# Column range of the padded depthwise convolution and SiLU in the SSD group loop

A Trainium2 kernel in Tile, reviewed for correctness before it was run.

## The reference

~~~python
import math
import jax, jax.numpy as jnp
from jax import lax
import numpy as np
D_MODEL = 1024
BATCH = 1
SEQ = 128
DEPTH = 1
DEC_BATCH = 1
DEC_SEQ = 1024
PAST_LEN = 128
GRID_W = 64
F_WIDTH = D_MODEL
F_GROUPS = 4
F_GROUP_W = F_WIDTH // F_GROUPS
D_INNER = 2 * D_MODEL
SSD_HEAD_DIM = 64
SSD_HEADS = D_INNER // SSD_HEAD_DIM
SSD_GROUPS = 8
D_STATE = 128
CONV_K = 3
CONV_DIM = D_INNER + 2 * SSD_GROUPS * D_STATE
CHUNK = 128
EPS = 1e-6
IN_WIDTH = 2 * F_WIDTH + D_INNER + CONV_DIM + 2 * SSD_HEADS + 2 * D_MODEL
kernel_name = "hybrid_fnet_ssd_prefix_diffusion_step"
def rmsnorm(x, w):
    xf = x.astype(jnp.float32)
    y = xf * lax.rsqrt(jnp.mean(xf * xf, axis=-1, keepdims=True) + EPS)
    return y.astype(x.dtype) * w
def grouped_rmsnorm(x, w, groups):
    shp = x.shape
    xf = x.astype(jnp.float32).reshape(shp[:-1] + (groups, shp[-1] // groups))
    y = xf * lax.rsqrt(jnp.mean(xf * xf, axis=-1, keepdims=True) + EPS)
    return y.reshape(shp).astype(x.dtype) * w
def centred_dwconv(u, w, b):
    out = lax.conv_general_dilated(
        u, w[:, None, :].astype(u.dtype), window_strides=(1,),
        padding=[(CONV_K // 2, CONV_K // 2)],
        dimension_numbers=("NWC", "WIO", "NWC"),
        feature_group_count=u.shape[-1])
    return out + b
def fourier_mix(u, on_grid):
    bt, L, _ = u.shape
    uf = u.astype(jnp.float32)
    if on_grid:
        rows = L // GRID_W
        uf = uf.reshape(bt, rows, GRID_W, F_GROUPS, F_GROUP_W)
        axes = (1, 2, 4)
    else:
        uf = uf.reshape(bt, L, F_GROUPS, F_GROUP_W)
        axes = (1, 3)
    out = jnp.fft.fftn(uf, axes=axes, norm="ortho").real
    return out.reshape(bt, L, F_WIDTH).astype(u.dtype)
def ssd_scan(x, dt, a, b_mat, c_mat, init_state):
    bt, L, H, P = x.shape
    G, N = b_mat.shape[-2], b_mat.shape[-1]
    R = H // G
    nc = L // CHUNK
    xf = x.astype(jnp.float32)
    dtf = dt.astype(jnp.float32)
    xdt = (xf * dtf[..., None]).reshape(bt, nc, CHUNK, G, R, P)
    bc = b_mat.astype(jnp.float32).reshape(bt, nc, CHUNK, G, N)
    cc = c_mat.astype(jnp.float32).reshape(bt, nc, CHUNK, G, N)
    da = (dtf * a.astype(jnp.float32)).reshape(bt, nc, CHUNK, G, R).transpose(0, 3, 4, 1, 2)
    acs = jnp.cumsum(da, axis=-1)
    seg = acs[..., :, None] - acs[..., None, :]
    tri = jnp.tril(jnp.ones((CHUNK, CHUNK), dtype=bool))
    lmat = jnp.exp(jnp.where(tri, seg, -jnp.inf))
    y_diag = jnp.einsum("bclgn,bcsgn,bgrcls,bcsgrp->bclgrp", cc, bc, lmat, xdt)
    decay_states = jnp.exp(acs[..., -1:] - acs)
    chunk_states = jnp.einsum("bcsgn,bgrcs,bcsgrp->bcgrpn", bc, decay_states, xdt)
    chunk_decay = jnp.exp(acs[..., -1])
    def step(s, inp):
        cs, cd = inp
        return s * cd[..., None, None] + cs, s
    s0 = init_state.astype(jnp.float32).reshape(bt, G, R, P, N)
    final, states_in = lax.scan(step, s0, (jnp.moveaxis(chunk_states, 1, 0), jnp.moveaxis(chunk_decay, 3, 0)))
    states_in = jnp.moveaxis(states_in, 0, 1)
    y_off = jnp.einsum("bclgn,bcgrpn,bgrcl->bclgrp", cc, states_in, jnp.exp(acs))
    y = (y_diag + y_off).reshape(bt, L, H, P).astype(x.dtype)
    return y, final.reshape(bt, H, P, N)
def bidir_ssd(xs, dt_f, dt_b, a_f, a_b, b_mat, c_mat, init_f, init_b):
    flip = lambda t: jnp.flip(t, axis=1)
    y_f, s_f = ssd_scan(xs, dt_f, a_f, b_mat, c_mat, init_f)
    y_b, s_b = ssd_scan(flip(xs), flip(dt_b), a_b, flip(b_mat), flip(c_mat), init_b)
    return y_f + flip(y_b), s_f, s_b
def trunk_layer(x, cond, init_f, init_b, on_grid, ada_w, ada_b, pre_w, post_w, w_in, conv_w, conv_b,
                dtb_f, dtb_b, alog_f, alog_b, d_skip, ssd_norm_w, fnet_w, w_branch_f, w_branch_s, w_out):
    bt, L, _ = x.shape
    ada = jax.nn.silu(cond) @ ada_w + ada_b
    shift, scale, gate = jnp.split(ada[:, None, :], 3, axis=-1)
    h = rmsnorm(x, pre_w) * (1.0 + scale) + shift
    p = h @ w_in
    cuts = np.cumsum([F_WIDTH, F_WIDTH, D_INNER, CONV_DIM, SSD_HEADS, SSD_HEADS, D_MODEL])
    u_f, g_f, z, xbc, dt_f, dt_b, mg_f, mg_s = jnp.split(p, cuts, axis=-1)
    f_out = ((fourier_mix(u_f, on_grid) @ fnet_w) * jax.nn.silu(g_f)) @ w_branch_f
    xbc = jax.nn.silu(centred_dwconv(xbc, conv_w, conv_b))
    xs, b_mat, c_mat = jnp.split(xbc, [D_INNER, D_INNER + SSD_GROUPS * D_STATE], axis=-1)
    xs = xs.reshape(bt, L, SSD_HEADS, SSD_HEAD_DIM)
    b_mat = b_mat.reshape(bt, L, SSD_GROUPS, D_STATE)
    c_mat = c_mat.reshape(bt, L, SSD_GROUPS, D_STATE)
    dtf = jax.nn.softplus(dt_f.astype(jnp.float32) + dtb_f)
    dtb = jax.nn.softplus(dt_b.astype(jnp.float32) + dtb_b)
    a_f = -jnp.exp(alog_f.astype(jnp.float32))
    a_b = -jnp.exp(alog_b.astype(jnp.float32))
    y, s_f, s_b = bidir_ssd(xs, dtf, dtb, a_f, a_b, b_mat, c_mat, init_f, init_b)
    y = (y + xs * d_skip[:, None]).reshape(bt, L, D_INNER)
    y = grouped_rmsnorm(y * jax.nn.silu(z), ssd_norm_w, SSD_GROUPS)
    s_out = y @ w_branch_s
    merged = jax.nn.sigmoid(mg_f) * f_out + jax.nn.sigmoid(mg_s) * s_out
    o = merged @ w_out
    return x + gate * rmsnorm(o, post_w), s_f, s_b
def setup_inputs(seed: int = 0) -> dict:
    key = jax.random.key(seed)
    ks = jax.random.split(key, 26)
    nrm = lambda k, shape, s: jax.random.normal(k, shape, jnp.float32) * s
    def dt_bias(k):
        u = jax.random.uniform(k, (DEPTH, SSD_HEADS), jnp.float32)
        dt0 = jnp.exp(u * (math.log(0.1) - math.log(0.001)) + math.log(0.001))
        return dt0 + jnp.log(-jnp.expm1(-dt0))
    st_shape = (DEC_BATCH, DEPTH, SSD_HEADS, SSD_HEAD_DIM, D_STATE)
    return {
        "x_prompt": nrm(ks[0], (BATCH, SEQ, D_MODEL), 1.0),
        "x_sample": nrm(ks[1], (DEC_BATCH, DEC_SEQ, D_MODEL), 1.0),
        "c": nrm(ks[2], (DEC_BATCH, D_MODEL), 1.0),
        "state_ssd_fwd": nrm(ks[3], st_shape, 0.05),
        "state_ssd_bwd": nrm(ks[4], st_shape, 0.05),
        "c_ctx": nrm(ks[5], (D_MODEL,), 1.0),
        "ada_w": nrm(ks[6], (DEPTH, D_MODEL, 3 * D_MODEL), 0.5 * D_MODEL ** -0.5),
        "ada_b": nrm(ks[7], (DEPTH, 3 * D_MODEL), 0.02),
        "pre_norm_w": 1.0 + nrm(ks[8], (DEPTH, D_MODEL), 0.1),
        "post_norm_w": 1.0 + nrm(ks[9], (DEPTH, D_MODEL), 0.1),
        "w_in": nrm(ks[10], (DEPTH, D_MODEL, IN_WIDTH), D_MODEL ** -0.5),
        "conv_w": nrm(ks[11], (DEPTH, CONV_K, CONV_DIM), CONV_K ** -0.5),
        "conv_b": nrm(ks[12], (DEPTH, CONV_DIM), 0.02),
        "dt_bias_fwd": dt_bias(ks[13]),
        "dt_bias_bwd": dt_bias(ks[14]),
        "a_log_fwd": jnp.log(jax.random.uniform(ks[15], (DEPTH, SSD_HEADS), jnp.float32, 1.0, 16.0)),
        "a_log_bwd": jnp.log(jax.random.uniform(ks[16], (DEPTH, SSD_HEADS), jnp.float32, 1.0, 16.0)),
        "d_skip": 1.0 + nrm(ks[17], (DEPTH, SSD_HEADS), 0.1),
        "ssd_norm_w": 1.0 + nrm(ks[18], (DEPTH, D_INNER), 0.1),
        "fnet_w": nrm(ks[19], (DEPTH, F_WIDTH, F_WIDTH), F_WIDTH ** -0.5),
        "w_branch_f": nrm(ks[20], (DEPTH, F_WIDTH, D_MODEL), F_WIDTH ** -0.5),
        "w_branch_s": nrm(ks[21], (DEPTH, D_INNER, D_MODEL), D_INNER ** -0.5),
        "w_out": nrm(ks[22], (DEPTH, D_MODEL, D_MODEL), D_MODEL ** -0.5),
    }
def reference(x_prompt, x_sample, c, state_ssd_fwd, state_ssd_bwd, c_ctx, ada_w, ada_b, pre_norm_w,
              post_norm_w, w_in, conv_w, conv_b, dt_bias_fwd, dt_bias_bwd, a_log_fwd, a_log_bwd, d_skip,
              ssd_norm_w, fnet_w, w_branch_f, w_branch_s, w_out):
    ctx_cond = c_ctx[None, :]
    zero_state = jnp.zeros((x_prompt.shape[0], SSD_HEADS, SSD_HEAD_DIM, D_STATE), jnp.float32)
    xp = x_prompt
    xl = x_sample
    new_f = []
    new_b = []
    for i in range(DEPTH):
        lw = (ada_w[i], ada_b[i], pre_norm_w[i], post_norm_w[i], w_in[i], conv_w[i], conv_b[i],
              dt_bias_fwd[i], dt_bias_bwd[i], a_log_fwd[i], a_log_bwd[i], d_skip[i], ssd_norm_w[i],
              fnet_w[i], w_branch_f[i], w_branch_s[i], w_out[i])
        xp, sf, sb = trunk_layer(xp, ctx_cond, zero_state, zero_state, False, *lw)
        new_f.append(sf)
        new_b.append(sb)
        xl, _, _ = trunk_layer(xl, c, state_ssd_fwd[:, i], state_ssd_bwd[:, i], True, *lw)
    new_state_ssd_fwd = jnp.stack(new_f, axis=1)
    new_state_ssd_bwd = jnp.stack(new_b, axis=1)
    return (xp, xl, new_state_ssd_fwd, new_state_ssd_bwd)
_drawn_inputs = setup_inputs
def setup_inputs(seed=0):
    import zlib
    import numpy as np
    out = dict(_drawn_inputs(seed))
    spreads = {}
    factors = {}
    for name, (base, spread) in spreads.items():
        noise = np.random.default_rng([zlib.crc32(name.encode()), seed]).standard_normal(out[name].shape)
        drawn = base * np.exp(spread * noise) if base else spread * noise
        out[name] = __import__('jax').numpy.asarray(drawn.astype(out[name].dtype))
    for name, factor in factors.items():
        out[name] = (out[name] * factor).astype(out[name].dtype)
    return out
~~~

## The kernel before

This version read memory that it had not written, or went out of bounds:

~~~text
RuntimeError: Attempt to read data for sbuf tensor xs00_2257 (id: 178) accessed memory that's potentially conflicting with
  - yt3_1878 (line 316, id: 157)
~~~

~~~python
import math
from contextlib import ExitStack
import numpy as np
import concourse.bass as bass
import concourse.tile as tile
from concourse import mybir
from concourse.masks import make_identity
from concourse._compat import with_exitstack
F32 = mybir.dt.float32
F32R = mybir.dt.float32r
AF = mybir.ActivationFunctionType
ALU = mybir.AluOpType
PSUM = bass.MemoryType.PSUM
DRAM = bass.MemoryType.DRAM
P = 128
DM = 1024
LC, LL = 128, 1024
T = LC + LL
KT = DM // P
TH = 384
NG = 8
EPS = 1e-6
NCH = T // P
GATES = (2, 3, 3, 3, 3, 3, 2, 3)
HR = 9
FH = HR * 64
EW = LC + FH
PADW = T + 3
U0, GF0, Z0, XS0, B0, C0, DT0, MF0, MS0 = 0, 8, 16, 32, 48, 56, 64, 65, 73
def col(c):
    return 1 if c == 0 else 2 + c * P
@with_exitstack
def tile_step(ctx, tc, a, o, dbg=None):
    nc = tc.nc
    V, S, G, PE = nc.vector, nc.scalar, nc.gpsimd, nc.tensor
    dbg = dbg or {}
    def f32(ap):
        return ap.bitcast(F32)
    def act(out, in_, func, bias=0.0, scale=1.0, **kw):
        S.activation(out, in_, func, bias=bias, scale=scale, **kw)
    def stt(out, in0, scalar, in1, op0, op1):
        V.scalar_tensor_tensor(out, in0, scalar, in1, op0=op0, op1=op1)
    def tt(out, in0, in1, op):
        V.tensor_tensor(out, in0, in1, op=op)
    def ts(out, in0, s1, op0, s2=None, op1=None):
        if s2 is None:
            V.tensor_scalar(out, in0, s1, None, op0=op0)
        else:
            V.tensor_scalar(out, in0, s1, s2, op0=op0, op1=op1)
    def split(hi, lo, src):
        S.copy(hi, src)
        tt(lo, src, f32(hi), ALU.subtract)
    def rsqrt(out, in_, bias, scale):
        act(out, in_, AF.Ln, bias=bias, scale=scale)
        act(out, out, AF.Exp, scale=-0.5)
    def mm3(ps, lhs, rhs, first, last):
        PE.matmul(ps, lhs[0], rhs[0], start=first, stop=False)
        PE.matmul(ps, lhs[0], rhs[1], start=False, stop=False)
        PE.matmul(ps, lhs[1], rhs[0], start=False, stop=last)
    def pool(name, bufs=1, **kw):
        return tc.tile_pool(name=name, bufs=bufs, reuse_waits="tile", **kw)
    cp = ctx.enter_context(pool("cp"))
    wp = ctx.enter_context(pool("wp", 2))
    bigA = ctx.enter_context(pool("bigA", 8))
    dp = ctx.enter_context(tc.tile_pool(name="dp", bufs=1, space=DRAM))
    psum = ExitStack()
    pm = psum.enter_context(pool("pm", 3, space=PSUM))
    pg = psum.enter_context(pool("pg", 5, space=PSUM))
    right = ExitStack()
    gq = right.enter_context(pool("gq", 6, side="right"))
    def gt_(name, n=TH + 1):
        return gq.tile([P, TH + 2], F32, tag="gt", name=name)[:, 0:n]
    def gps(name):
        return pg.tile([P, 512], F32, tag="g", name=name)
    d_acs = dp.tile([NCH, 64, P], F32, name="d_acs")
    d_dec = dp.tile([64, 8], F32, name="d_dec")
    d_eo = dp.tile([9, P, EW], F32, name="d_eo")
    d_gf = dp.tile([8, P, T], F32, name="d_gf")
    d_mf = dp.tile([8, P, T], F32, name="d_mf")
    d_ms = dp.tile([8, P, T], F32, name="d_ms")
    d_y = dp.tile([16, P, T], F32, name="d_y")
    d_acc = dp.tile([8, P, T], F32, name="d_acc")
    d_gp = dp.tile([2, DM], F32, name="d_gp")
    ident = cp.tile([P, P], F32, name="ident")
    make_identity(nc, ident)
    ones = cp.tile([P, P], F32, name="ones")
    V.memset(ones, 1.0)
    onesr = cp.tile([P, P], F32R, name="onesr")
    V.tensor_copy(onesr, ones)
    eps1 = cp.tile([P, 1], F32, name="eps1")
    V.memset(eps1, EPS)
    eps4 = cp.tile([P, 1], F32, name="eps4")
    V.memset(eps4, 4 * EPS)
    conv = cp.tile([P, 32, 4], F32, name="conv")
    dcol = cp.tile([P, 16], F32, name="dcol")
    nwcol = cp.tile([P, 16], F32, name="nwcol")
    kwN = cp.tile([P, NCH, P], F32, name="kwN")
    decB = cp.tile([P, 64, 8], F32, name="decB")
    def load_w(src, name):
        wl = wp.tile([P, 8, P], F32R, tag="wl", name=f"wl_{name}")
        wh = wp.tile([P, 8, P], F32R, tag="wh", name=f"wh_{name}")
        wr = wp.tile([P, 8, P], F32, tag="wr", name=f"wr_{name}")
        nc.sync.dma_start(wr, src)
        split(wh, wl, wr)
        return wh, wl
    def kmm(ps, w, rhs, k, sl):
        mm3(ps, (w[0][:, k, :], w[1][:, k, :]), (rhs[k][:, 0, sl], rhs[k][:, 1, sl]), k == 0, k == KT - 1)
    def gemm(src, rhs, name, pl=None):
        w = load_w(src, name)
        for t in range(3):
            ps = (pl or pm).tile([P, 512], F32, tag="mm", name=f"mm_{name}_{t}")
            for k in range(KT):
                kmm(ps[:, :TH], w, rhs, k, slice(t * TH, (t + 1) * TH))
            yield t, ps[:, :TH]
    def gemm_k(ws, rhs, pss, ahead=None):
        for k in range(KT):
            if ahead:
                ahead(k)
            for w, p3 in zip(ws, pss):
                for t in range(3):
                    kmm(p3[t][:, :TH], w, rhs, k, slice(t * TH, (t + 1) * TH))
        return [[(t, p3[t][:, :TH]) for t in range(3)] for p3 in pss]
    hT = [bigA.tile([P, 2, T], F32R, tag="A", name=f"hT{k}") for k in range(KT)]
    sc = cp.tile([P, KT, 32], F32, name="sc")
    with pool("sp") as sp:
        cT = sp.tile([P, KT, 2], F32, name="cT")
        nc.sync.dma_start(cT, a["condT"])
        adab = sp.tile([P, 2, KT, 2], F32, name="adab")
        nc.sync.dma_start(adab, a["adab"])
        prew = sp.tile([P, KT, 2], F32, name="prew")
        nc.sync.dma_start(prew, a["prew"])
        xt = []
        for k in range(KT):
            x = sp.tile([P, T], F32, tag="xt", name=f"xt{k}", bufs=8)
            nc.sync.dma_start(x, a["xT"][:, k])
            xt.append(x)
        u = sp.tile([P, KT, 2], F32, name="u")
        ts(u, cT, 0.5, ALU.mult)
        th = sp.tile([P, KT, 2], F32, name="th")
        act(th, u, AF.Tanh)
        V.memset(sc, 0.0)
        stt(sc[:, :, 0:2], th, 1.0, u, ALU.add, ALU.mult)
        ts(adab[:, 1], adab[:, 1], 1.0, ALU.add)
        ps_s = [gps(f"ps_s{t}") for t in range(3)]
        for k in range(0, KT, 2):
            sq = [sp.tile([P, T], F32, tag="sq", name=f"sq{k + i}", bufs=3) for i in range(2)]
            for i in range(2):
                act(sq[i], xt[k + i], AF.Square)
            tt(sq[0], sq[0], sq[1], ALU.add)
            for t in range(3):
                PE.matmul(ps_s[t][:, :TH], ones, sq[0][:, t * TH : (t + 1) * TH], start=k == 0, stop=k == KT - 2)
        rstd = sp.tile([P, T], F32, name="rstd")
        for t in range(3):
            rsqrt(rstd[:, t * TH : (t + 1) * TH], ps_s[t][:, :TH], eps1, 1.0 / DM)
        first = [load_w(a["w_in"][U0 + j], f"u0{j}") for j in range(2)]
        aw = []
        for j in range(KT):
            w = sp.tile([P, KT, 2, P], F32, tag="aw", name=f"aw{j}", bufs=4)
            nc.sync.dma_start(w, a["ada_ss"][j])
            aw.append(w)
        nc.sync.dma_start(conv, a["convc"])
        nc.sync.dma_start(dcol, a["dcol"])
        nc.sync.dma_start(nwcol, a["nwcol"])
        V.tensor_scalar(conv, conv, 0.5, None, op0=ALU.mult)
        def modulated(j):
            ps = gps(f"ps_a{j}")
            for k in range(4):
                for q in range(4):
                    kk = k + 4 * (q // 2)
                    PE.matmul(ps[q * 32 : q * 32 + 32, 0:P], sc[:, kk, :], aw[j][:, kk, q % 2, :],
                              start=k == 0, stop=k == 3, tile_position=(0, q * 32))
            arow = sp.tile([P, P], F32, tag="arow", name=f"arow{j}", bufs=2)
            V.tensor_copy(arow, ps[:, 0:P])
            ps = gps(f"ps_t{j}")
            PE.transpose(ps[:, 0:P], arow, ident)
            col_ = sp.tile([P, 2, 2], F32, tag="col", name=f"col{j}", bufs=2)
            tv = ps[:, 0:P].rearrange("p (h q m) -> p h q m", h=2, q=2)
            tt(col_, tv[:, 0, :, 0:2], adab[:, :, j, :], ALU.add)
            tt(col_, tv[:, 1, :, 0:2], col_, ALU.add)
            tt(col_[:, 1], col_[:, 1], prew[:, j, :], ALU.mult)
            tt(xt[j], xt[j], rstd, ALU.mult)
            for (i, c0, c1) in ((0, 0, LC), (1, LC, T)):
                ts(xt[j][:, c0:c1], xt[j][:, c0:c1], col_[:, 1, i : i + 1], ALU.mult, col_[:, 0, i : i + 1], ALU.add)
            split(hT[j][:, 0, :], hT[j][:, 1, :], xt[j])
        pss = [[pm.tile([P, 512], F32, tag="mm", name=f"mm_u00_{t}") for t in range(3)],
               [gps(f"mm_u01_{t}") for t in range(3)]]
        u0 = gemm_k(first, hT, pss, modulated)
    def dt_phase(fp):
        dtc = cp.tile([64, 3], F32, name="dtc")
        nc.sync.dma_start(dtc, a["dtc"])
        tot = cp.tile([64, NCH], F32, name="tot")
        dec = cp.tile([64, 8], F32, name="dec")
        act(dtc[:, 2:3], dtc[:, 1:2], AF.Exp)
        xall = fp.tile([P, T], F32, name="dtx")
        for t, ps in gemm(a["w_in"][DT0], hT, "dt"):
            act(xall[0:64, t * TH : (t + 1) * TH], ps[0:64, :], AF.Identity, bias=dtc[:, 0:1])
        for t in range(3):
            x_ = xall[0:64, t * TH : (t + 1) * TH]
            y_, r_, s_, p_ = (gt_(f"dt{t}{i}", TH)[0:64] for i in range(4))
            act(y_, x_, AF.Abs)
            act(y_, y_, AF.Exp, scale=-1.0)
            act(r_, y_, AF.Ln, bias=ones[0:64, 0:1], scale=0.5)
            act(r_, r_, AF.Exp, scale=-1.0)
            stt(s_, y_, 0.5, r_, ALU.mult, ALU.mult)
            act(s_, s_, AF.Square)
            ts(p_, s_, 1.0 / 15, ALU.mult)
            for c in (13, 11, 9, 7, 5, 3):
                stt(p_, p_, 1.0 / c, s_, ALU.add, ALU.mult)
            stt(r_, p_, 1.0, r_, ALU.add, ALU.mult)
            ts(s_, x_, 0.0, ALU.max)
            act(p_, s_, AF.Exp, scale=-1.0)
            tt(y_, y_, r_, ALU.mult)
            tt(y_, y_, s_, ALU.add)
            tt(r_, r_, p_, ALU.mult)
            tt(r_, r_, s_, ALU.add)
            act(r_, r_, AF.Ln)
            stt(x_, x_, 0.0, r_, ALU.min, ALU.add)
            ts(y_, y_, dtc[:, 2:3], ALU.mult, -1.0, ALU.mult)
            V.memset(p_, 1.0)
            for i in range(3):
                c0, c1 = i * P, (i + 1) * P
                V.tensor_tensor_scan(s_[0:32, c0:c1], p_[0:32, c0:c1], y_[0:32, c0:c1], 0.0,
                                     op0=ALU.mult, op1=ALU.add)
                rv = slice(c1 - 1, c0 - 1 if c0 else None, -1)
                V.tensor_tensor_scan(s_[32:64, rv], p_[32:64, rv], y_[32:64, rv], 0.0, op0=ALU.mult, op1=ALU.add)
            c3 = slice(3 * t, 3 * t + 3)
            sv = s_.rearrange("p (c l) -> p c l", l=P)
            nc.sync.dma_start(d_acs[c3].rearrange("c q l -> q c l"), sv)
            V.tensor_copy(tot[0:32, c3].unsqueeze(2), sv[0:32, :, P - 1 : P])
            V.tensor_copy(tot[32:64, c3].unsqueeze(2), sv[32:64, :, 0:1])
            tt(x_, x_, s_, ALU.subtract)
            tt(p_.rearrange("p (c l) -> p c l", l=P), x_.rearrange("p (c l) -> p c l", l=P),
               tot[:, c3].unsqueeze(2).broadcast_to([64, 3, P]), ALU.add)
            act(xall[64:P, t * TH : (t + 1) * TH], p_, AF.Exp)
        act(dec[0:32], tot[0:32, 1:9], AF.Exp)
        act(dec[32:64], tot[32:64, 8:0:-1], AF.Exp)
        nc.sync.dma_start(d_dec, dec)
        nc.sync.dma_start(decB, d_dec.partition_broadcast(P))
        return xall
    def dt_natural(src):
        for c0 in (0, 3, 6):
            ps = gps(f"dtt{c0}")
            for i in range(3):
                PE.transpose(ps[:, i * P : (i + 1) * P], src[:, (c0 + i) * P : (c0 + i + 1) * P], ident)
            V.tensor_copy(kwN[:, c0 : c0 + 3, :], ps[:, 0:TH].rearrange("p (c q) -> p c q", q=P))
    def gate_rows(pl, ps):
        ab = pl.tile([P, 2, 512], F32, name="abg")
        nc.sync.dma_start(ab, a["abg"])
        k2 = pl.tile([P, 64], F32, name="k2")
        nc.sync.dma_start(k2, a["k_sum"])
        for k in range(4):
            ws = []
            for i in range(2):
                w = pl.tile([P, DM], F32, tag="wg", name=f"wg{k}{i}", bufs=2)
                nc.sync.dma_start(w, a["ada_g"][k + 4 * i])
                ws.append(w)
            for q in range(4):
                PE.matmul(ps[0][q * 32 : q * 32 + 32, :], sc[:, k + 4 * (q // 2), :],
                          ws[q // 2][:, (q % 2) * 512 : (q % 2) * 512 + 512],
                          start=k == 0, stop=k == 3, tile_position=(0, q * 32))
        tt(ab[:, 0], ps[0], ab[:, 0], ALU.add)
        PE.matmul(ps[1][0:64], k2, ab[:, 0], start=True, stop=True)
        tt(ab[0:64, 0], ps[1][0:64], ab[0:64, 1], ALU.mult)
        for q in range(2):
            nc.sync.dma_start(d_gp[:, q * 512 : q * 512 + 512], ab[q * 32 : q * 32 + 2, 0])
    gates = [(GF0 + i, "f", d_gf, i) for i in range(8)]
    gates += [(MF0 + i, "m", d_mf, i) for i in range(8)] + [(MS0 + i, "m", d_ms, i) for i in range(8)]
    def gate(n):
        for _ in range(min(n, len(gates))):
            chunk, kind, dst, i = gates.pop(0)
            for t, ps in gemm(a["w_in"][chunk], hT, f"g{chunk}"):
                gt = gt_(f"gt{chunk}_{t}", TH)
                act(gt, ps, AF.Tanh, scale=0.5)
                if kind == "f":
                    stt(gt, gt, 1.0, ps, ALU.add, ALU.mult)
                nc.sync.dma_start(dst[i][:, t * TH : (t + 1) * TH], gt)
    with pool("fp") as fp:
        fc = fp.tile([P, 2, 257], F32, name="fc")
        nc.sync.dma_start(fc, a["k_fc"])
        cs128 = fp.tile([P, 2, P], F32, name="cs128")
        nc.sync.dma_start(cs128, a["k_cs128"])
        csg = fp.tile([P, 2, 2, 5, FH], F32R, name="csg")
        for i in range(2):
            for s in range(5):
                et = fp.tile([P, EW], F32, tag="et", name=f"csr{i}{s}", bufs=2)
                nc.sync.dma_start(et[:, 0:FH], a["k_csg"][:, i, s])
                split(csg[:, i, 0, s], csg[:, i, 1, s], et[:, 0:FH])
        ny = fp.tile([P, 2, 5, 32], F32R, name="ny")
        V.memset(f32(ny), 0.0)
        nyc = fp.tile([P, 32], F32, name="nyc")
        V.memset(nyc, 0.0)
        for g in range(4):
            eo = []
            ctxu = []
            for j in range(2):
                ut = fp.tile([P, LC + 17 * 65], F32, tag="ut", name=f"ut{g}{j}", bufs=2)
                lat = ut[:, LC:].rearrange("p (r c) -> p r c", c=65)
                for t, ps in gemm(a["w_in"][U0 + 2 * g + j], hT, f"u{g}{j}") if g else u0[j]:
                    if t == 0:
                        S.copy(ut[:, 0:LC], ps[:, 0:LC])
                        S.copy(lat[:, 0:4, 0:64], ps[:, LC:TH].rearrange("p (r c) -> p r c", c=64))
                    else:
                        r0 = 4 + 6 * (t - 1)
                        S.copy(lat[:, r0 : r0 + 6, 0:64], ps.rearrange("p (r c) -> p r c", c=64))
                V.tensor_copy(lat[:, 0:16, 64:65], lat[:, 0:16, 0:1])
                V.tensor_copy(lat[:, 16, :], lat[:, 0, :])
                e = fp.tile([P, 2, FH], F32, tag="eo", name=f"eo{g}{j}", bufs=2)
                for i, op in ((0, ALU.add), (1, ALU.subtract)):
                    tt(e[:, i].rearrange("p (r c) -> p r c", c=64), lat[:, 0:HR, 0:64], lat[:, 16:7:-1, 64:0:-1], op)
                eo.append(e)
                ctxu.append(ut)
            if g == 1:
                dtr = dt_phase(fp)
            if g == 3:
                dt_natural(dtr)
            yt = fp.tile([P, 2, 2, 5, P], F32R, tag="yt", name=f"yt{g}")
            yc = fp.tile([P, 257], F32, tag="yc", name=f"yc{g}")
            for i in range(2):
                w0, w1 = (0, 129) if i == 0 else (129, 257)
                n = w1 - w0
                for grp in ((0, 1, 2), (3, 4)):
                    ps = gps(f"cd{g}{i}{grp[0]}")
                    for m, s in enumerate(grp):
                        mt = P if s < 4 else 64
                        for j in range(2):
                            PE.matmul(ps[:mt, m * n : (m + 1) * n], eo[j][:, i, s * P : s * P + mt], fc[:, j, w0:w1],
                                      start=j == 0, stop=j == 1)
                    for m0, m1, mt in ((0, 3, P),) if grp[0] == 0 else ((0, 1, P), (1, 2, 64)):
                        s0 = grp[0] + m0
                        src = ps[:mt, m0 * n : m1 * n].rearrange("p (s c) -> p s c", c=n)
                        hi = yt[:mt, 0, i, s0 : s0 + m1 - m0, :]
                        lo = yt[:mt, 1, i, s0 : s0 + m1 - m0, :]
                        S.copy(hi, src[:, :, 0:P])
                        tt(lo, src[:, :, 0:P], f32(hi), ALU.subtract)
                        if i == 0:
                            for rep in range(3):
                                nh = ny[:mt, 0, s0 : s0 + m1 - m0, 4 * rep + g : 4 * rep + g + 1]
                                nl = ny[:mt, 1, s0 : s0 + m1 - m0, 4 * rep + g : 4 * rep + g + 1]
                                S.copy(nh, src[:, :, P : P + 1])
                                tt(nl, src[:, :, P : P + 1], f32(nh), ALU.subtract)
            ps = gps(f"cdc{g}")
            for j in range(2):
                PE.matmul(ps[:, 0:257], ctxu[j][:, 0:LC], fc[:, j, :], start=j == 0, stop=j == 1)
            S.copy(yc, ps[:, 0:257])
            for rep in range(3):
                V.tensor_copy(nyc[:, 4 * rep + g : 4 * rep + g + 1], yc[:, P : P + 1])
            for i in range(2):
                et = fp.tile([P, EW], F32, tag="et", name=f"et{g}{i}", bufs=2)
                ps = gps(f"tdc{g}{i}")
                PE.matmul(ps[:, 0:P], yc[:, 0:P] if i == 0 else yc[:, 129:257], cs128[:, i, :], start=True, stop=True)
                V.tensor_copy(et[:, 0:LC], ps[:, 0:P])
                for h in range(2):
                    ps = gps(f"td{g}{i}{h}")
                    for s in range(5):
                        mt = P if s < 4 else 64
                        sl = slice(h * 288, h * 288 + 288)
                        mm3(ps[:, 0:288], (yt[:mt, 0, i, s, :], yt[:mt, 1, i, s, :]),
                            (csg[:mt, i, 0, s, sl], csg[:mt, i, 1, s, sl]), s == 0, s == 4)
                    (S.copy if h else V.tensor_copy)(et[:, LC + h * 288 : LC + h * 288 + 288], ps[:, 0:288])
                nc.sync.dma_start(d_eo[2 * g + i], et)
        et = fp.tile([P, EW], F32, tag="et", name="etn", bufs=2)
        ps = gps("tnc")
        PE.matmul(ps[0:32, 0:P], nyc, cs128[:, 0, :], start=True, stop=True)
        V.tensor_copy(et[0:32, 0:LC], ps[0:32, 0:P])
        for h in range(2):
            ps = gps(f"tn{h}")
            for s in range(5):
                mt = P if s < 4 else 64
                sl = slice(h * 288, h * 288 + 288)
                mm3(ps[0:32, 0:288], (ny[:mt, 0, s, :], ny[:mt, 1, s, :]),
                    (csg[:mt, 0, 0, s, sl], csg[:mt, 0, 1, s, sl]), s == 0, s == 4)
            V.tensor_copy(et[0:32, LC + h * 288 : LC + h * 288 + 288], ps[0:32, 0:288])
        nc.sync.dma_start(d_eo[8][0:32], et[0:32])
        gate(2)
    with pool("ss") as ss, pool("sx") as sx:
        decv = decB.rearrange("p (d g h) k -> p d g h k", d=2, g=NG)
        kwv = kwN.rearrange("p c (w d g h) -> p c w d g h", w=2, d=2, g=NG)
        knv, wsv = kwv[:, :, 0], kwv[:, :, 1]
        cr = [ss.tile([P, PADW + 1], F32, name=f"cr{i}") for i in range(2)]
        for t_ in cr:
            G.memset(t_, 0.0)
        crn = [0]
        def evac_pad(dst, t, ps, fn):
            if t == 0:
                fn(dst[:, 1 : 1 + LC], ps[:, 0:LC])
                fn(dst[:, 130 : 130 + TH - LC], ps[:, LC:TH])
            else:
                c0 = 2 + t * TH
                fn(dst[:, c0 : c0 + TH], ps)
        def conv_silu(chunk, cidx, dst, name):
            r = cr[crn[0] % 2]
            crn[0] += 1
            for t, ps in gemm(a["w_in"][chunk], hT, name):
                evac_pad(r, t, ps, S.copy)
            w = conv[:, cidx]
            n = PADW - 2
            ts(dst[:, 1 : 1 + n], r[:, 1 : 1 + n], w[:, 1:2], ALU.mult, w[:, 3:4], ALU.add)
            stt(dst[:, 1 : 1 + n], r[:, 0:n], w[:, 0:1], dst[:, 1 : 1 + n], ALU.mult, ALU.add)
            stt(dst[:, 1 : 1 + n], r[:, 2 : 2 + n], w[:, 2:3], dst[:, 1 : 1 + n], ALU.mult, ALU.add)
            act(r[:, 1 : 1 + LC], dst[:, 1 : 1 + LC], AF.Tanh)
            act(r[:, 130 : 130 + LL], dst[:, 130 : 130 + LL], AF.Tanh)
            stt(dst[:, 1 : 1 + n], r[:, 1 : 1 + n], 1.0, dst[:, 1 : 1 + n], ALU.add, ALU.mult)
        for g in range(NG):
            bt = ss.tile([P, PADW + 1], F32, tag="bt", name=f"bt{g}")
            ct = ss.tile([P, PADW + 1], F32, tag="ct", name=f"ct{g}")
            xs = [sx.tile([P, PADW + 1], F32, tag=f"xs{j}", name=f"xs{g}{j}") for j in range(2)]
            conv_silu(B0 + g, g, bt, f"b{g}")
            for j in range(2):
                conv_silu(XS0 + 2 * g + j, 16 + 2 * g + j, xs[j], f"x{g}{j}")
            conv_silu(C0 + g, 8 + g, ct, f"c{g}")
            xb = ss.tile([P, NCH, 256], F32, tag="xb", name=f"xb{g}")
            bn = ss.tile([P, 2, NCH, P], F32R, tag="bn", name=f"bn{g}")
            for c0 in range(0, NCH, 4):
                n = min(4, NCH - c0)
                ps = gps(f"tb{g}_{c0}")
                for i in range(n):
                    PE.transpose(ps[:, i * P : (i + 1) * P], bt[:, col(c0 + i) : col(c0 + i) + P], ident)
                pv = ps[:, 0 : n * P].rearrange("p (c q) -> p c q", q=P)
                S.copy(bn[:, 0, c0 : c0 + n], pv)
                tt(bn[:, 1, c0 : c0 + n], pv, f32(bn[:, 0, c0 : c0 + n]), ALU.subtract)
            for c0 in range(0, NCH, 2):
                n = min(2, NCH - c0)
                ps = gps(f"tr{g}_{c0}")
                for i in range(n):
                    for j in range(2):
                        PE.transpose(ps[:, (2 * i + j) * P : (2 * i + j + 1) * P],
                                     xs[j][:, col(c0 + i) : col(c0 + i) + P], ident)
                S.copy(xb[:, c0 : c0 + n, :], ps[:, 0 : n * 256].rearrange("p (c q) -> p c q", q=256))
            st = ss.tile([P, 8, 2, 256], F32, tag="st", name=f"st{g}")
            nc.sync.dma_start(st[:, 0], a["s0"][g])
            def states(cf, cb, name):
                xw = ss.tile([P, 2, 256], F32, tag="xw", name=f"xw{g}_{name}", bufs=1)
                xh, xl = (ss.tile([P, 2, 256], F32R, tag=f"x{i}", name=f"x{i}{g}_{name}", bufs=2) for i in "hl")
                for d, c in ((0, cf), (1, cb)):
                    tt(xw[:, d].rearrange("p (h q) -> p h q", h=4), xb[:, c].rearrange("p (h q) -> p h q", h=4),
                       wsv[:, c, d, g, :].unsqueeze(2).broadcast_to([P, 4, 64]), ALU.mult)
                split(xh, xl, xw)
                ps = gps(f"st{g}_{name}")
                if cf == cb:
                    mm3(ps, (bn[:, 0, cf], bn[:, 1, cf]), [x.rearrange("p d q -> p (d q)") for x in (xh, xl)], True, True)
                else:
                    for d, c in ((0, cf), (1, cb)):
                        mm3(ps[:, d * 256 : d * 256 + 256], (bn[:, 0, c], bn[:, 1, c]), (xh[:, d], xl[:, d]), True, True)
                return ps
            ps = states(0, 0, "c")
            so = ss.tile([P, 512], F32, tag="xw", name=f"so{g}", bufs=1)
            S.copy(so, ps)
            nc.sync.dma_start(o["sout"][g], so)
            for k in range(7):
                ps = states(1 + k, 8 - k, f"{k}")
                tt(st[:, k + 1].rearrange("p d (h q) -> p d h q", h=4),
                   st[:, k].rearrange("p d (h q) -> p d h q", h=4),
                   decv[:, :, g, :, k].unsqueeze(3).broadcast_to([P, 2, 4, 64]), ALU.mult)
                tt(st[:, k + 1].rearrange("p d q -> p (d q)"), st[:, k + 1].rearrange("p d q -> p (d q)"), ps, ALU.add)
            for c in range(NCH):
                cc = slice(col(c), col(c) + P)
                ab = ss.tile([P, 2, 4, P], F32, tag=f"d{c % 2}", name=f"ab{g}_{c}")
                for d in range(2):
                    nc.sync.dma_start(ab[:, d].rearrange("p h l -> p (h l)"),
                                      d_acs[c, d * 32 + g * 4 : d * 32 + g * 4 + 4, :]
                                      .rearrange("q l -> (q l)").partition_broadcast(P))
                e = ss.tile([P, 2, 4, P], F32, tag=f"d{2 + c % 2}", name=f"e{g}_{c}")
                G.affine_select(e[:, 0], ab[:, 0], [[0, 4], [1, P]], ALU.is_ge, -1e30, base=0, channel_multiplier=-1)
                G.affine_select(e[:, 1], ab[:, 1], [[0, 4], [-1, P]], ALU.is_ge, -1e30, base=0, channel_multiplier=1)
                for d in range(2):
                    for h in range(4):
                        act(e[:, d, h], e[:, d, h], AF.Exp, bias=knv[:, c, d, g, h : h + 1])
                pcb = gps(f"cb{g}_{c}")
                PE.matmul(pcb[:, 0:P], bt[:, cc], ct[:, cc], start=True, stop=True)
                tt(e[:, 0], e[:, 0], e[:, 1], ALU.add)
                tt(e[:, 0], e[:, 0], pcb[:, 0:P].unsqueeze(1).broadcast_to([P, 4, P]), ALU.mult)
                if c > 0:
                    act(ab, ab, AF.Exp)
                    for d in range(2):
                        tt(ab[:, d], ab[:, d], ct[:, cc].unsqueeze(1).broadcast_to([P, 4, P]), ALU.mult)
                py = gps(f"y{g}_{c}")
                for j in range(2):
                    for i in range(1 if c == 0 else 3):
                        for h in (2 * j, 2 * j + 1):
                            r0 = (h % 2) * 64
                            hs = slice(h * 64, h * 64 + 64)
                            if i == 0:
                                lhs, rhs = xb[:, c, hs], e[:, 0, h]
                            else:
                                lhs, rhs = st[:, c - 1 if i == 1 else 8 - c, i - 1, hs], ab[:, i - 1, h]
                            PE.matmul(py[r0 : r0 + 64, j * P : j * P + P], lhs, rhs, start=i == 0,
                                      stop=c == 0 or i == 2, tile_position=(0, r0))
                for j in range(2):
                    stt(xs[j][:, cc], xs[j][:, cc], dcol[:, 2 * g + j : 2 * g + j + 1], py[:, j * P : j * P + P],
                        ALU.mult, ALU.add)
            gate(GATES[g])
            for j in range(2):
                for t, ps in gemm(a["w_in"][Z0 + 2 * g + j], hT, f"z{g}{j}"):
                    zt = gt_(f"zt{g}{j}{t}", TH)
                    act(zt, ps, AF.Tanh, scale=0.5)
                    stt(zt, zt, 1.0, ps, ALU.add, ALU.mult)
                    for w0, w1, z0 in ((1, 1 + LC, 0), (2 + LC, 2 + TH, LC)) if t == 0 else ((2 + t * TH, 2 + t * TH + TH, 0),):
                        tt(xs[j][:, w0:w1], xs[j][:, w0:w1], zt[:, z0 : z0 + w1 - w0], ALU.mult)
            for t in range(3):
                w0, w1 = 1 + t * 386, min(1 + (t + 1) * 386, PADW)
                q0, q1 = gt_(f"q0{g}{t}", w1 - w0), gt_(f"q1{g}{t}", w1 - w0)
                act(q0, xs[0][:, w0:w1], AF.Square)
                act(q1, xs[1][:, w0:w1], AF.Square)
                tt(q0, q0, q1, ALU.add)
                qh, ql = (gq.tile([P, TH + 2], F32R, tag="gt", name=f"q{i}{g}{t}") for i in "hl")
                n = w1 - w0
                split(qh[:, 0:n], ql[:, 0:n], q0)
                ps = gps(f"ns{g}{t}")[:, 0:n]
                PE.matmul(ps, onesr, qh[:, 0:n], start=True, stop=False)
                PE.matmul(ps, onesr, ql[:, 0:n], start=False, stop=True)
                rsqrt(q1, ps, eps4, 1.0 / 256)
                for j in range(2):
                    stt(xs[j][:, w0:w1], xs[j][:, w0:w1], nwcol[:, 2 * g + j : 2 * g + j + 1], q1, ALU.mult, ALU.mult)
            for j in range(2):
                nc.sync.dma_start(d_y[2 * g + j][:, 0:LC], xs[j][:, 1 : 1 + LC])
                nc.sync.dma_start(d_y[2 * g + j][:, LC:T], xs[j][:, 130 : 130 + LL])
        gate(len(gates))
    right.close()
    psum.close()
    with ExitStack() as c2:
        pp = c2.enter_context(pool("pp", 8, space=PSUM))
        def pps(name):
            return pp.tile([P, 512], F32, tag="mm", name=name)
        with pool("eop", 8) as eop, pool("fn") as fn:
            m1 = fn.tile([P, 3], F32, name="m1")
            nc.sync.dma_start(m1, a["k_m"])
            eo = []
            for i in range(8):
                t_ = eop.tile([P, 2, EW], F32R, tag="eo", name=f"eo{i}")
                er = fn.tile([P, T], F32, tag="vg", name=f"er{i}", bufs=2)
                nc.sync.dma_start(er[:, 0:EW], d_eo[i])
                split(t_[:, 0], t_[:, 1], er[:, 0:EW])
                eo.append(t_)
            nyr = []
            for nm, src, wd, i in (("r", d_eo[8][0:12], EW, 1), ("w", a["fnyq"], DM, 2)):
                raw = fn.tile([12, wd], F32, tag="vg", name=f"ny{nm}l", bufs=2)
                hi = fn.tile([12, wd], F32R, name=f"ny{nm}h")
                nc.sync.dma_start(raw, src)
                S.copy(hi, raw)
                tt(raw, raw, f32(hi), ALU.subtract)
                tt(raw, raw, f32(hi), ALU.subtract)
                stt(hi, raw, m1[0:12, i : i + 1], f32(hi), ALU.mult, ALU.add)
                nyr.append(hi)
            gate_rows(fn, [pps(f"ps_g{i}") for i in range(2)])
            f1 = []
            for f in range(8):
                raw = wp.tile([P, 4, 2, P], F32, tag="wr", name=f"fr{f}")
                wc = fn.tile([P, 4, P], F32, tag="wc", name=f"wc{f}")
                wl = wp.tile([P, 2, 4, P], F32R, tag="wl", name=f"fl{f}")
                wh = wp.tile([P, 2, 4, P], F32R, tag="wh", name=f"fh{f}")
                nc.sync.dma_start(raw, a["fw"][f])
                stt(wc, raw[:, :, 1], m1[:, 0:1], raw[:, :, 0], ALU.mult, ALU.add)
                tt(raw[:, :, 1], raw[:, :, 1], raw[:, :, 0], ALU.subtract)
                split(wh[:, 0], wl[:, 0], wc)
                split(wh[:, 1], wl[:, 1], raw[:, :, 1])
                vg = fn.tile([P, T], F32, tag="vg", name=f"vg{f}", bufs=2)
                nc.sync.dma_start(vg, d_gf[f])
                f1t = bigA.tile([P, 2, T], F32R, tag="A", name=f"f1_{f}")
                vgv = vg[:, LC:].rearrange("p (r c) -> p r c", c=64)
                mn = fn.tile([P, 7, 65], F32, tag="mn", name=f"mn{f}")
                for c0, n, r0, r1 in ((0, TH, 0, 4), (TH, EW - TH, 4, 9)):
                    pa = pps(f"pa{f}{c0}")[:, 0:n]
                    pb = pps(f"pb{f}{c0}")[:, 0:n]
                    for g in range(4):
                        for i, ps in ((0, pa), (1, pb)):
                            e = eo[2 * g + i]
                            mm3(ps, (wh[:, i, g, :], wl[:, i, g, :]), (e[:, 0, c0 : c0 + n], e[:, 1, c0 : c0 + n]),
                                g == 0, g == 3 and i == 1)
                    PE.matmul(pa, nyr[1][:, f * P : (f + 1) * P], nyr[0][:, c0 : c0 + n], start=False, stop=True)
                    bs = fn.tile([P, TH], F32, tag="bs", name=f"bs{f}{c0}", bufs=2)[:, 0:n]
                    S.copy(bs, pb)
                    off = LC if c0 == 0 else 0
                    pav = pa[:, off:].rearrange("p (r c) -> p r c", c=64)
                    bsv = bs[:, off:].rearrange("p (r c) -> p r c", c=64)
                    q0, q1 = max(r0, 1), min(r1, 8)
                    tt(mn[:, q0 - 1 : q1 - 1, 0:64], pav[:, q0 - r0 : q1 - r0, :], bsv[:, q0 - r0 : q1 - r0, :], ALU.subtract)
                    tt(bs, pa, bs, ALU.add)
                    if c0 == 0:
                        tt(vg[:, 0:LC], bs[:, 0:LC], vg[:, 0:LC], ALU.mult)
                    tt(vgv[:, r0:r1, :], bsv, vgv[:, r0:r1, :], ALU.mult)
                V.tensor_copy(mn[:, :, 64:65], mn[:, :, 0:1])
                tt(vgv[:, 9:16, :], mn[:, ::-1, 64:0:-1], vgv[:, 9:16, :], ALU.mult)
                split(f1t[:, 0], f1t[:, 1], vg)
                f1.append(f1t)
        bigB = c2.enter_context(pool("bigB", 8))
        with pool("br") as br:
            def branch(src, rhs, gate_d, name, add, last, ahead=None):
                res = []
                for d in range(8):
                    if ahead:
                        ahead(d)
                    gl = br.tile([P, T], F32, tag="gl", name=f"gl_{name}{d}", bufs=4)
                    nc.sync.dma_start(gl, gate_d[d])
                    if add:
                        pv = br.tile([P, T], F32, tag="gl", name=f"pv_{name}{d}", bufs=4)
                        nc.sync.dma_start(pv, d_acc[d])
                    if last:
                        mt = bigB.tile([P, 2, T], F32R, tag="B", name=f"mg{d}")
                        res.append(mt)
                    if d in (0, 7):
                        w = load_w(src(d), f"{name}{d}")
                        it = gemm_k([w], rhs, [[pps(f"mm_{name}{d}_{t}") for t in range(3)]])[0]
                    else:
                        it = gemm(src(d), rhs, f"{name}{d}", pp)
                    for t, ps in it:
                        sl = slice(t * TH, (t + 1) * TH)
                        if last:
                            stt(gl[:, sl], gl[:, sl], 1.0, ps, ALU.add, ALU.mult)
                            tt(gl[:, sl], gl[:, sl], pv[:, sl], ALU.add)
                            split(mt[:, 0, sl], mt[:, 1, sl], gl[:, sl])
                            continue
                        ac = br.tile([P, TH], F32, tag="ac", name=f"ac_{name}{d}{t}", bufs=2)
                        stt(ac, gl[:, sl], 1.0, ps, ALU.add, ALU.mult)
                        if add:
                            tt(ac, ac, pv[:, sl], ALU.add)
                        nc.sync.dma_start(d_acc[d][:, sl], ac)
                return res
            def load_y(pool, tag, i):
                t_ = pool.tile([P, 2, T], F32R, tag=tag, name=f"y{i}")
                yr = br.tile([P, T], F32, tag="gl", name=f"yr{i}", bufs=4)
                nc.sync.dma_start(yr, d_y[i])
                split(t_[:, 0], t_[:, 1], yr)
                return t_
            yA, yB = [], []
            branch(lambda d: a["wbf"][d], f1, d_mf, "bf", False, False, lambda d: yA.append(load_y(bigB, "B", d)))
            branch(lambda d: a["wbs"][d, 0], yA, d_ms, "bsa", True, False,
                   lambda d: yB.append(load_y(bigA, "A", 8 + d)))
            mg = branch(lambda d: a["wbs"][d, 1], yB, d_ms, "bsb", True, True)
        with pool("fo") as fo:
            gp = fo.tile([P, 2, DM], F32, name="gp")
            nc.sync.dma_start(gp, d_gp.partition_broadcast(P))
            wo = []
            for k in range(KT):
                w = bigA.tile([P, 2, DM], F32R, tag="A", name=f"wo{k}")
                wr = wp.tile([P, DM], F32, tag="wr", name=f"wor{k}")
                nc.sync.dma_start(wr, a["w_out"][k * P : (k + 1) * P, :])
                split(w[:, 0], w[:, 1], wr)
                wo.append(w)
            for tks in ((0, 1), (2, 3), (4,), (5,), (6,), (7,), (8,)):
                xrs, pss = [], []
                for tk in tks:
                    xr = fo.tile([P, DM], F32, tag="xr", name=f"xr{tk}", bufs=2)
                    nc.sync.dma_start(xr, a["x"][tk * P : (tk + 1) * P, :])
                    xrs.append(xr)
                    pss.append([pps(f"o{tk}{q}") for q in range(2)])
                for k in range(KT):
                    for i, tk in enumerate(tks):
                        for q in range(2):
                            tsl = slice(tk * P, (tk + 1) * P)
                            sl = slice(q * 512, q * 512 + 512)
                            mm3(pss[i][q], (mg[k][:, 0, tsl], mg[k][:, 1, tsl]), (wo[k][:, 0, sl], wo[k][:, 1, sl]),
                                k == 0, k == KT - 1)
                for i, tk in enumerate(tks):
                    ssum = fo.tile([P, 2], F32, tag="ssum", name=f"ssum{tk}", bufs=2)
                    ot = fo.tile([P, DM], F32, tag="ot", name=f"ot{tk}", bufs=2)
                    rs = fo.tile([P, 1], F32, tag="rs", name=f"rs{tk}", bufs=2)
                    for q in range(2):
                        act(ot[:, q * 512 : q * 512 + 512], pss[i][q], AF.Square, accum_out=ssum[:, q : q + 1])
                    tt(rs, ssum[:, 0:1], ssum[:, 1:2], ALU.add)
                    act(rs, rs, AF.Sqrt, bias=eps4, scale=1.0 / DM)
                    V.reciprocal(rs, rs)
                    for q in range(2):
                        sl = slice(q * 512, q * 512 + 512)
                        stt(ot[:, sl], pss[i][q], rs, gp[:, 0 if tk == 0 else 1, sl], ALU.mult, ALU.mult)
                        tt(ot[:, sl], ot[:, sl], xrs[i][:, sl], ALU.add)
                        nc.sync.dma_start(o["y"][tk * P : (tk + 1) * P, sl], ot[:, sl])
def layout(i):
    A = {k: np.asarray(v) for k, v in i.items()}
    f = np.float32
    r = {}
    x = np.concatenate([A["x_prompt"][0], A["x_sample"][0]], 0)
    r["x"] = x
    r["xT"] = x.T.reshape(KT, P, T).transpose(1, 0, 2)
    r["condT"] = np.stack([A["c_ctx"], A["c"][0]], 1).reshape(KT, P, 2).transpose(1, 0, 2)
    aw = A["ada_w"][0].reshape(KT, P, 3, KT, P)
    r["ada_ss"] = aw[:, :, :2].transpose(3, 1, 0, 2, 4)
    r["ada_g"] = aw[:, :, 2].reshape(KT, P, DM)
    ab = A["ada_b"][0]
    r["adab"] = np.repeat(ab[: 2 * DM].reshape(2, KT, P).transpose(2, 0, 1)[..., None], 2, 3)
    abg = np.zeros((4, 32, 2, 512), f)
    abg[:2, :2, 0] = ab[2 * DM :].reshape(2, 1, 512)
    abg[:2, :2, 1] = A["post_norm_w"][0].reshape(2, 1, 512)
    r["abg"] = abg.reshape(P, 2, 512)
    r["k_sum"] = np.concatenate([np.eye(64), np.eye(64)], 0)
    r["prew"] = np.repeat(A["pre_norm_w"][0].reshape(KT, P).T[..., None], 2, 2)
    def chunks(w, n):
        return w.reshape(KT, P, n, P).transpose(2, 1, 0, 3)
    w = A["w_in"][0]
    d0 = 8 * DM
    dt = np.concatenate([w[:, d0 : d0 + 64], np.zeros((DM, 64), f)], 1)
    w = np.concatenate([w[:, :d0], dt, w[:, d0 + 64 :]], 1)
    r["w_in"] = chunks(w, 81)
    cw = np.concatenate([A["conv_w"][0], A["conv_b"]], 0)
    cw = cw.reshape(4, 32, P).transpose(2, 1, 0)
    r["convc"] = np.concatenate([cw[:, 16:], cw[:, :16]], 1)
    dtc = np.zeros((64, 3), f)
    dtc[:, 0] = np.concatenate([A["dt_bias_fwd"][0], A["dt_bias_bwd"][0]])
    dtc[:, 1] = np.concatenate([A["a_log_fwd"][0], A["a_log_bwd"][0]])
    r["dtc"] = dtc
    r["dcol"] = np.repeat(A["d_skip"][0], 64).reshape(16, P).T
    r["nwcol"] = A["ssd_norm_w"][0].reshape(16, P).T
    s0 = np.stack([A["state_ssd_fwd"][0, 0], A["state_ssd_bwd"][0, 0]])
    r["s0"] = s0.reshape(2, NG, 4, 64, P).transpose(1, 4, 0, 2, 3).reshape(NG, P, 2, 256)
    fw = A["fnet_w"][0].reshape(4, 256, DM)
    w2 = np.concatenate([fw[:, 128:129], fw[:, 255:128:-1]], 1)
    fw = np.stack([fw[:, :128], w2]).reshape(2, 4, P, 8, P)
    r["fw"] = fw.transpose(3, 2, 1, 0, 4)
    r["fnyq"] = np.concatenate([A["fnet_w"][0][128::256]] * 3, 0)
    r["wbf"] = chunks(A["w_branch_f"][0], 8)
    r["wbs"] = A["w_branch_s"][0].reshape(2, KT, P, 8, P).transpose(3, 0, 2, 1, 4)
    r["w_out"] = A["w_out"][0]
    j = np.arange(256)[:, None].astype(np.float64)
    kj = np.arange(128)[None].astype(np.float64)
    ang = 2 * np.pi * ((j * kj) % 256) / 256
    nyq = np.where(j % 2 == 0, 1.0, -1.0)
    r["k_fc"] = np.concatenate([np.cos(ang), nyq, np.sin(ang)], 1).reshape(2, P, 257).transpose(1, 0, 2)
    t = np.arange(128)
    ang = 2 * np.pi * ((t[:, None] * t[None]) % 128) / 128
    r["k_cs128"] = np.stack([np.cos(ang), np.sin(ang)], 1) * (0.5 / math.sqrt(128 * 256))
    rr, cc = np.divmod(np.arange(FH), 64)
    num = (4 * rr[:, None] * rr[None] + cc[:, None] * cc[None]) % 64
    ang = 2 * np.pi * num / 64
    wt = np.where((rr == 0) | (rr == 8), 0.5, 1.0)[:, None] * (0.5 / 512)
    cs = np.zeros((2, 5 * P, FH))
    cs[0, :FH] = np.cos(ang) * wt
    cs[1, :FH] = np.sin(ang) * wt
    r["k_csg"] = cs.reshape(2, 5, P, FH).transpose(2, 0, 1, 3)
    m = np.zeros((P, 3))
    m[1:, 0] = 1.0
    m[8:12, 1] = 1.0
    m[4:8, 2] = 1.0
    r["k_m"] = m
    return {k: np.ascontiguousarray(v, dtype=f) for k, v in r.items()}
OUTS = {"y": (T, DM), "sout": (NG, P, 512)}
def kernel(**inputs):
    import concourse.bacc as _bacc
    import concourse.tile as _tile
    from concourse.bass_utils import run_bass_kernel_spmd as _run
    arrays = layout(inputs)
    nc = _bacc.Bacc("TRN2", target_bir_lowering=False, num_devices=1)
    ins = {k: nc.dram_tensor(f"in_{k}", v.shape, F32, kind="ExternalInput").ap() for k, v in arrays.items()}
    outs = {k: nc.dram_tensor(f"out_{k}", s, F32, kind="ExternalOutput").ap() for k, s in OUTS.items()}
    with _tile.TileContext(nc) as tc:
        tile_step(tc, ins, outs)
    res = _run(nc, [{f"in_{k}": v for k, v in arrays.items()}], core_ids=[0]).results[0]
    y = res["out_y"]
    s = res["out_sout"].reshape(NG, P, 2, 4, 64).transpose(2, 0, 3, 4, 1).reshape(2, 1, 1, 32, 64, P)
    return (np.ascontiguousarray(y[:LC])[None], np.ascontiguousarray(y[LC:])[None],
            np.ascontiguousarray(s[0]), np.ascontiguousarray(s[1]))
~~~

## The change

Each SSD group keeps its convolved B, C and x chunks in padded tiles: a leading pad column, 128 prompt columns, a gap column, 1024 sample columns and a trailing pad. The change lengthens the span that `conv_silu` computes by one column, from `PADW - 2` to `PADW - 1`, so that the trailing pad column of the destination is also written. The grouped RMS norm later walks the same tiles in three contiguous slices that run up to `PADW`, pad columns included. With the longer span every column of those slices holds a value computed for the current group.

~~~diff
--- before.py
+++ after.py
@@ -392,9 +392,9 @@
             crn[0] += 1
             for t, ps in gemm(a["w_in"][chunk], hT, name):
                 evac_pad(r, t, ps, S.copy)
             w = conv[:, cidx]
-            n = PADW - 2
+            n = PADW - 1
             ts(dst[:, 1 : 1 + n], r[:, 1 : 1 + n], w[:, 1:2], ALU.mult, w[:, 3:4], ALU.add)
             stt(dst[:, 1 : 1 + n], r[:, 0:n], w[:, 0:1], dst[:, 1 : 1 + n], ALU.mult, ALU.add)
             stt(dst[:, 1 : 1 + n], r[:, 2 : 2 + n], w[:, 2:3], dst[:, 1 : 1 + n], ALU.mult, ALU.add)
             act(r[:, 1 : 1 + LC], dst[:, 1 : 1 + LC], AF.Tanh)
~~~

## The check

The check is the build for the chip, then a run in the instruction-level simulator with its race detector on. The run must end, and the outputs must be finite and agree with the reference within bounds. The ways it can end:

A. it passes
B. a data race: two accesses to the same memory (SBUF, PSUM or DRAM) that nothing orders, a PSUM bank conflict among them
C. a semaphore race: a wait that different increments can meet, or an increment or clear that is not ordered with a wait and can change what the wait sees
D. deadlock or hang: instructions wait on each other for ever, whether the build finds the cycle, the simulator stops, or the run times out
E. NaN or inf turns up in an output or on the way
F. wrong values: finite, but they differ from the reference by more than the check allows
G. a read of memory that was never written or still holds another tile's data, or an access out of bounds
H. the build refuses the kernel: no space, an operand or instruction that the hardware rules do not allow, or a check of the builder such as low-precision accumulation
I. the chip stops the program with an error

## The review, before the run

**Bounds of the changed span.** `PADW = T + 3 = 1155`, and `cr`, `bt`, `ct` and `xs` are all `PADW + 1 = 1156` columns wide. With `n = 1154` the destination is `dst[:, 1:1155]`. The three taps read `r[:, 0:1154]`, `r[:, 1:1155]` and `r[:, 2:1156]`. The last tap ends exactly at the tile width, so nothing leaves the tile.

**Are the taps initialised?** `G.memset(t_, 0.0)` clears both `cr` tiles completely.
- `evac_pad` writes 1..128, 130..385, 386..769 and 770..1153.
- The two Tanh calls overwrite 1..128 and 130..1153 only.
- Columns 0, 129, 1154 and 1155 therefore stay zero through every reuse of `cr`.
- The new column is `0.5*(w0*r[1153] + b)`, then multiplied by `r[1154] + 1.0 = 1`, which is finite.

**The reader that failed.** The norm uses `w0, w1 = 1 + t * 386, min(1 + (t + 1) * 386, PADW)`, giving 1..386, 387..772 and 773..1154.
- With the old `n = 1153` the last written column was 1153. `act(q0, xs[0][:, w0:w1], AF.Square)` at t=2 then read unwritten column 1154. That matches the reported conflict of `xs00` with the older `yt3`.
- Now 1..1154 are all written. Columns 0 and 1155 of `xs` remain unwritten, and no instruction reads them.
- Other readers use `col(c)` slices (1..128 and 130..1153), the z-gate windows and the output DMAs, all inside the written range.

**Effect of the pad columns on values.** The ones matmul sums over partitions, so each column is normalised alone. Columns 129 and 1154 skip the z gate but stay finite. `eps4` keeps the Ln argument positive. The stores to `d_y` take 1..128 and 130..1153, so pads never reach an output.

**Norm shapes.** The widths are 386, 386 and 382, all even and within the `TH + 2 = 386` `gt` tile and one PSUM bank. `onesr`, `qh` and `ql` are all F32R and written through rounding outputs. Each iteration takes four `gt` tiles against six buffers.

**Ordering.** The change adds no tile, engine or semaphore. `cr`, `xs`, `bt` and `ct` are pool tiles, so the wider accesses enter the same tracked dependencies. The in-place `stt` on `dst` has identical input and output ranges.

**PSUM accumulation.** In `py` and in the two-direction `states`, each column block finishes before the next `start` in that bank and quadrant. `pm` 3 plus `pg` 5 is eight banks, and `pp` takes eight after both close.

**Code after the old stopping point.** The failure came in group 0, so later phases have not yet been exercised by this run.
- Gates: `gate(2)` plus the 22 in `GATES` covers all 24, so `d_gf`, `d_mf` and `d_ms` are complete.
- `d_eo` rows 0..7 are written over all 704 columns. Row 8 is written in 32 partitions and 12 are read.
- Nyquist packing: `raw - 2*hi`, masked and added to `hi`, yields hi or lo per row, so the 12 rows give the three product terms.
- Mirror rows: `mn` entries 0..6 come from rows 1..3 and 4..7, and column 64 is copied before the reversed read.
- Branches: `bigB` holds eight `yA` tiles and then eight `mg` tiles; `bigA` goes `f1`, `yB`, `wo`. Each reuse follows the last reader in code order.
- Scale: 2·sigmoid on both branches is matched by `eps4` in the final norm.

**Numerics.** The conv coefficients are halved once, so `(tanh + 1) * dst` is SiLU. The grouped norm's sums of squares use a hi/lo F32R pair against exact ones. Masking precedes Exp, so no overflow arises there.

**Least trusted place.** The Fourier and branch phases after the SSD loop deserve the least trust. They are checked here by reading alone, and the earlier run never compared outputs.

A 0.88, B 0.02, C 0.01, D 0.01, E 0.01, F 0.04, G 0.02, H 0.01, I 0.00

Forecast: A.

## The result

The version passed the check.

## Why

**Written span against read span.** The earlier run decides the cause as far as its message goes: a read of `xs00` touched bytes that still counted as `yt3`. `yt3` came from the `fp` pool, closed before `sx` opened, so a column of `xs00` that nothing had written could still belong to it.

The only reader that passes the convolution's old end is the norm. Its slices are `w0, w1 = 1 + t * 386, min(1 + (t + 1) * 386, PADW)`. With `PADW = 1155` the third covers columns 773..1154. The old `n = PADW - 2 = 1153` wrote columns 1..1153, so column 1154 was read unwritten by `act(q0, xs[0][:, w0:w1], AF.Square)`. With `n = PADW - 1 = 1154` the writes cover 1..1154. The z gate's windows, the `col(c)` slices and the stores to `d_y` all end at 1153 or earlier.

**Third tap.** `r[:, 2 : 2 + n]` now ends at 1156, exactly the width `PADW + 1`. One more column would leave the tile. The new reads that fall in the pads of `r`, columns 1154 and 1155, are defined because `G.memset(t_, 0.0)` clears each whole `cr` tile.

**Pads staying zero between uses.** The two `cr` tiles are cleared once and then used in turn. `evac_pad` writes 1..128 and 130..1153, and the Tanh is split into `r[:, 1 : 1 + LC]` and `r[:, 130 : 130 + LL]`. Columns 129 and 1154 are therefore never overwritten.

Widening the Tanh to one run over 1..1154 would have been a dangerous slip. Later uses of that `cr` would find tanh values in columns 129 and 1154 where the convolution needs zero padding. The tokens beside the pads would be wrong while every number stayed finite (not run).

**Value in the new column.** It becomes half of `w0` times the last sample input plus the bias, and then `(r + 1.0) * dst` with `r[1154] = 0` leaves it unchanged. It is finite. The `onesr` matmul sums over partitions, so this column enters no other column's norm, and `eps4` keeps the argument of Ln positive. The column is not stored.

**Order.** The vector engine writes column 1154 of `xs`; the scalar engine squares it; the vector engine scales it in place. All three name the same pool tile, so Tile derives the waits from those accesses. The change adds no tile, slot or semaphore. For the next group, the first write to the single `xs0` or `xs1` slot waits for the `d_y` stores of the previous group's tile.

**After the old stopping point.** The passing run reaches the end, and its outputs agree with the reference. That covers gates, Fourier mixing, the three `branch` calls and the final projection together.

**Not settled.** The message names two tensors but neither the reading instruction nor the column; these come from counting. The two runs differ in one line only, so that line removed the failure. Whether shortening the norm's last slice to stop at 1153 would also pass is not run.

## On a chip

The pass does not show how close the outputs are with the chip's own Ln, Exp and Tanh tables. The Trainium skill's page "ScalarE: Activation LUTs" describes the activation functions as piecewise cubics and gives a measured error for Exp, and nothing shown tells whether the simulator evaluates the same tables. No chip run is shown.

## The review in hindsight

The forecast was right. The deciding step was to set the end of the norm's last slice, column 1154, against the last column the convolution wrote, 1153 before and 1154 after. The review then checked the cost of the extra column on the input side: "The last tap ends exactly at the tile width, so nothing leaves the tile", together with the list of `cr` columns that stay zero through reuse. It also closed the question of whether the pad could reach a result, by noting that each column is normalised alone and that the stores skip it.

It rightly gave least trust to the phases past the old stopping point, which the earlier run shown had not exercised. "That matches the reported conflict" is as strong as the message allows, since the tool named the tensors and not the instruction.

## What to carry to other kernels

When a tile has pad columns, write down the first and last column of every writer and every reader, and compare them as numbers. One reader that walks the whole padded width is enough to touch a column nobody wrote. When a stencil's output span is widened, recount the last tap against the tile width, and check that the pads of a reused input buffer are still zero on the second use and that the extra output column stays out of the results.
